# A change to a kernel

A Trainium2 kernel in raw Bass. Each change is traced through the code before it is run; then its result is given, and at the end why.

## The inputs

From the reference program:

~~~python
D_MODEL = 1024
BATCH = 1
SEQ = 512
DEPTH = 1
DEC_BATCH = 8
DEC_SEQ = 8
PAST_LEN = 1024
PAGE_SIZE = 128
MIX_DIM = D_MODEL
ATTN_DIM = MIX_DIM // 2
CONV_CH = MIX_DIM - ATTN_DIM
HEAD_DIM = 64
N_HEADS = ATTN_DIM // HEAD_DIM
N_KV_HEADS = 2
GQA_GROUP = N_HEADS // N_KV_HEADS
KV_DIM = N_KV_HEADS * HEAD_DIM
WINDOW = 128
ATTN_BLOCK = WINDOW
CONV_WIDTH = 31
IN_DIM = ATTN_DIM + 2 * KV_DIM + 2 * CONV_CH
SPLITS = [ATTN_DIM, ATTN_DIM + KV_DIM, ATTN_DIM + 2 * KV_DIM, ATTN_DIM + 2 * KV_DIM + CONV_CH]
PEER_HEADS = 8
N_KEYS = 128
N_EXPERTS = N_KEYS * N_KEYS
PEER_TOPK = 16
PEER_QDIM = 256
PEER_HALF = PEER_QDIM // 2
PEER_CHUNK = 128
EPS = 1e-6
NEG = -1e30
kernel_name = "hymba_swa_sink_conformer_peer_step"
_drawn_inputs = setup_inputs
def setup_inputs(seed: int = 0) -> dict:
    key = jax.random.key(seed)
    ks = jax.random.split(key, 24)
    f32 = jnp.float32
    wbuf = min(WINDOW, PAST_LEN)
    nrm = lambda k, shape, scale: jax.random.normal(k, shape, f32) * scale
    gain = lambda k, shape: 1.0 + 0.02 * jax.random.normal(k, shape, f32)
    return {
        'x_prompt': nrm(ks[0], (BATCH, SEQ, D_MODEL), 1.0),
        'x_sample': nrm(ks[1], (DEC_BATCH, DEC_SEQ, D_MODEL), 1.0),
        'cache_k': nrm(ks[2], (DEPTH, DEC_BATCH, wbuf, N_KV_HEADS, HEAD_DIM), 1.0),
        'cache_v': nrm(ks[3], (DEPTH, DEC_BATCH, wbuf, N_KV_HEADS, HEAD_DIM), 1.0),
        'state_conv': nrm(ks[4], (DEPTH, DEC_BATCH, CONV_WIDTH - 1, CONV_CH), 0.5),
        'norm1_g': gain(ks[5], (DEPTH, D_MODEL)),
        'w_in': nrm(ks[6], (DEPTH, D_MODEL, IN_DIM), D_MODEL ** -0.5),
        'q_norm_g': gain(ks[7], (DEPTH, HEAD_DIM)),
        'k_norm_g': gain(ks[8], (DEPTH, HEAD_DIM)),
        'attn_sinks': nrm(ks[9], (DEPTH, N_HEADS), 0.5),
        'conv_w': nrm(ks[10], (DEPTH, CONV_WIDTH, CONV_CH), CONV_WIDTH ** -0.5),
        'conv_b': nrm(ks[11], (DEPTH, CONV_CH), 0.02),
        'conv_ln_g': gain(ks[12], (DEPTH, CONV_CH)),
        'conv_ln_b': nrm(ks[13], (DEPTH, CONV_CH), 0.02),
        'conv_pw_w': nrm(ks[14], (DEPTH, CONV_CH, CONV_CH), CONV_CH ** -0.5),
        'attn_out_g': gain(ks[15], (DEPTH, ATTN_DIM)),
        'conv_out_g': gain(ks[16], (DEPTH, CONV_CH)),
        'w_out': nrm(ks[17], (DEPTH, MIX_DIM, D_MODEL), MIX_DIM ** -0.5),
        'norm2_g': gain(ks[18], (DEPTH, D_MODEL)),
        'peer_wq': nrm(ks[19], (DEPTH, D_MODEL, PEER_HEADS * PEER_QDIM), D_MODEL ** -0.5),
        'peer_keys': nrm(ks[20], (DEPTH, PEER_HEADS, 2, N_KEYS, PEER_HALF), PEER_HALF ** -0.5),
        'peer_u': nrm(ks[21], (DEPTH, N_EXPERTS, D_MODEL), D_MODEL ** -0.5),
        'peer_v': nrm(ks[22], (DEPTH, N_EXPERTS, D_MODEL), 0.5),
    }
def setup_inputs(seed=0):
    import zlib
    import numpy as np
    out = dict(_drawn_inputs(seed))
    spreads = {}
    factors = {'k_norm_g': 2.861, 'attn_sinks': 3.561, 'conv_ln_b': 2.704}
    for name, (base, spread) in spreads.items():
        noise = np.random.default_rng([zlib.crc32(name.encode()), seed]).standard_normal(out[name].shape)
        drawn = base * np.exp(spread * noise) if base else spread * noise
        out[name] = __import__('jax').numpy.asarray(drawn.astype(out[name].dtype))
    for name, factor in factors.items():
        out[name] = (out[name] * factor).astype(out[name].dtype)
    return out
~~~

## The kernel

This version passes the check below. Parts that the changes do not touch are left out, as marked.

~~~python
import math
from contextlib import ExitStack
import concourse.bass as bass
from concourse import mybir
ALU = mybir.AluOpType
ACT = mybir.ActivationFunctionType
F32 = mybir.dt.float32
F32R = mybir.dt.float32r
I32 = mybir.dt.int32
U32 = mybir.dt.uint32
BF16 = mybir.dt.bfloat16
AX_X = mybir.AxisListType.X
P = 128
D = 1024
DC = D // P
# ... lines 16 to 29 left out
PH = 8
NM = 2 * PH
# ... lines 32 to 35 left out
RING = 4
HALF = T // 2
DT = 384
# ... lines 39 to 82 left out
GELU_IN_V = {13: 1}
A_ORDER = [_m for _i in range(PH) for _m in (_i, _i + PH)]
def row_of(r, u, v):
    table, r = (u, r) if r < UROW else (v, r - UROW)
    return (0, r, table) if r < NPICK else (1, r - NPICK, table)
COLS = {}
_at = 0
for _n, _w in (("g1", DC), ("g2", DC), ("ga", CC), ("gc", CC), ("qg", 1), ("kg", 1), ("cb", CC), ("lg", CC),
               ("lb", CC), ("cw", CC * TAPS), ("sinkp", NH), ("sinks", 1), ("iota", NKEY)):
    COLS[_n] = _at
    _at += _w
NCOL = _at
BLOCKS = ["K", "Q0", "Q1", "Q2", "Q3", "V"]
for _c in range(CC):
    BLOCKS += [f"val{_c}", f"gate{_c}"]
ROW_WO = len(BLOCKS) + 2
BLOCKS += ["woa0", "woa1", "pw0", "pw1"] + [f"woa{_m}" for _m in range(2, DC)] + [f"wob{_m}" for _m in range(DC)]
BLOCKS += [f"wqb{_m}" for _m in range(9)] + ["pwb0", "pwb1", "wqb9", "wqb10"]
BLOCKS += [f"wo{_m}" for _m in range(DC)] + [f"wqb{_m}" for _m in range(11, NM)] + [f"wqa{_m}" for _m in A_ORDER]
def block_row(n):
    name = BLOCKS[n]
    if name[:2] == "wo":
        return ROW_WO + int(name[-1])
    if name[:2] == "pw":
        return ROW_WO - 2 + int(name[-1])
    return ROW_WO + DC + int(name[3:]) if name[:2] == "wq" else n
def block_use(n):
    name = BLOCKS[n]
    if name[:3] == "val":
        return f"glu{2 * int(name[3:])}"
# ... lines 113 to 118 stand in the diff
def psum_plan():
    plan = [("ms1", 6, 7), ("K", 0, 1), ("Q0", 2, 3), ("Kn", 6, 7), ("Q1", 4, 5), ("Q0n", 6, 7), ("Q2", 0, 1),
            ("Q1n", 6, 7), ("Q3", 2, 3), ("Q2n", 6, 7), ("V", 4, 5), ("Q3n", 6, 7)]
    plan += [("glu0", 0, 1), ("S0", 4, 5)]
    for u in range(CC):
        plan += [(f"glu{2 * u + 1}", 2, 3), (f"PT{u}", 6, 7), (f"S{u + 1}", 4, 5)]
        plan += [(f"glu{2 * u + 2}", 0, 1) if u < CC - 1 else ("taps", 0, 1), (f"O{u}", 6)]
    plan += [("PT4", 6, 7), ("S5", 4, 5), ("O4", 6), ("PT5", 6, 7), ("O5", 6)]
    plan += [("mean", 2), ("msA", 4), ("var", 3), ("woa0", 0), ("woa1", 1), ("pw0", 5), ("pw1", 6), ("pw2", 7), ("pw3", 2)]
    plan += [("woa2", 3), ("woa3", 0), ("msC", 4), ("woa4", 1), ("woa5", 5), ("woa6", 6), ("woa7", 7)]
    plan += [(f"wob{m}", (2, 3, 0, 1, 5, 2, 3, 5)[m]) for m in range(DC)]
    query = [(f"wqb{m}", 6 + m % 2) for m in range(NM)]
    score = [(f"scb{m}", 6 + m % 2 if m < 3 else 1 if m < 7 else 4 if m < 10 else 0) for m in range(NM - 1)]
    score += [(f"scb{NM - 1}", 7)]
    plan += [("ms2", 4), ("S6", 0, 1), query[0], query[1], score[0], ("SS", 2, 3), ("PT6", 4, 5), ("S7", 0, 1), query[2], score[1]]
    plan += [("O6", 5), query[3], score[2], ("PT7", 4, 5), query[4], score[3], ("O7", 5), ("meanb", 4)]
    plan += [query[5], score[4], ("PTS", 2, 3), query[6], score[5], ("varb", 5), ("OS", 4), query[7], score[6]]
    plan += [query[8], score[7], ("msAb", 0), ("pwb0", 1), ("pwb1", 2), ("pwb2", 3), ("pwb3", 5), query[9], score[8], ("msCb", 0)]
    plan += [query[10], score[9]] + [(f"wo{m}", (1, 2, 3, 5)[m % 4]) for m in range(DC)] + [("ms2b", 4)]
    for m in range(11, NM):
        plan += [query[m], score[m - 1]]
    for k, m in enumerate(A_ORDER):
        plan += [(f"wqa{m}", k % 2), (f"sca{A_ORDER[k - 1]}", 2 + (k - 1) % 2) if k else score[NM - 1]]
    plan += [(f"sca{A_ORDER[-1]}", 3)]
    plan += [(f"xt{TA}", 0, 1), (f"xt{TB}", 0, 1)]
    plan += [(f"tr{t}", t) for t in range(DTI)] + [(f"ht{TA}", 4, 5), (f"ht{TB}", 2, 3)]
    return plan
def hymba_peer(nc, xT_d, wblk_d, cols_d, maskp_d, masks_d, ident_d, ckT_d, cv_d, state_d, keysT_d, u_d, v_d, uT_d,
               gm_d, y_d, pk_d, pv_d, pc_d, sk_d, sv_d, sc_d):
    use = {}
    held = {}
    after = {}
# ... lines 151 to 156 left out
        after[name] = [n for n in {last[b]: 0 for b in banks} if n]
        for b in banks:
            last[b] = name
    with ExitStack() as ctx:
        def sb(name, shape, dt=F32):
            return ctx.enter_context(nc.sbuf_tensor(name, shape, dt))[:]
        def sem(name):
            return ctx.enter_context(nc.semaphore(name))
        ps = [ctx.enter_context(nc.psum_tensor(f"ps{i}", [P, 1024], F32)) for i in range(4)]
        hT = sb("hT", [P, DC, T])
        with ExitStack() as gemms:
            def eb(name, shape, dt=F32):
                return gemms.enter_context(nc.sbuf_tensor(name, shape, dt))[:]
            xn = eb("xn", [P, DC, T])
            wring = eb("wring", [P, RING, D])
            q2T = eb("q2T", [P, 2, T])
            keysT = eb("keysT", [P, NM, NKEY])
        with ExitStack() as gates:
            def gb(name, shape, dt=F32):
                return gates.enter_context(nc.sbuf_tensor(name, shape, dt))[:]
# ... lines 177 to 180 left out
        with ExitStack() as picking:
            picking.enter_context(nc.sbuf_tensor("until_gates", [P, 9 * D], F32))
# ... lines 183 to 194 left out
        with ExitStack() as mixer:
            def mb(name, shape, dt=F32):
                return mixer.enter_context(nc.sbuf_tensor(name, shape, dt))[:]
# ... lines 198 to 205 left out
        with ExitStack() as u_tiles:
            xh = u_tiles.enter_context(nc.sbuf_tensor("xh", [P, DC, DT], F32R))[:]
            xl = u_tiles.enter_context(nc.sbuf_tensor("xl", [P, DC, DT], F32R))[:]
        Gl_even = sb("Gl_even", [P, NBLK, JG, TBLK])
        gest = sb("gest", [P, 2, 2 * DT])
        hi = sb("hi", [P, 2, D], F32R)
        lo = sb("lo", [P, 2, D], F32R)
# ... lines 213 to 218 left out
        tsv = sb("tsv", [P, len(TILES), NM, TOPK])
        tsi = sb("tsi", [P, len(TILES), NM, TOPK], U32)
        with ExitStack() as late:
            def lb(name, shape, dt=F32):
                return late.enter_context(nc.sbuf_tensor(name, shape, dt))[:]
# ... lines 224 to 248 left out
        with ExitStack() as routing:
            def rb(name, shape, dt=F32):
                return routing.enter_context(nc.sbuf_tensor(name, shape, dt))[:]
# ... lines 252 to 264 left out
        def high_of(s):
            if s < U_GATE and s % 3 == 2:
                return hi_third
            return hi[:, (s % 3 if s < U_GATE else s % 2), :]
# ... lines 269 to 281 left out
        w_in = [sem(f"w_landed{i}") for i in range(RING)]
# ... lines 283 to 289 left out
        s_rs = sem("rstd_ready")
        s_xn = sem("xn_ready")
        s_xg = sem("x_times_gain_ready")
        s_kc = sem("k_chunk_used")
        s_kr = sem("k_scaled")
        s_sqk = sem("sq_qk_ready")
        s_qk = sem("qk_ready")
        s_v = sem("v_ready")
        s_sig = sem("sigmoid_ready")
        s_glu = sem("glu_ready")
        s_stpad = sem("state_landed")
        s_pz = sem("pad_zeroed")
        s_conv_a = sem("conv_group_a")
        s_conv_b = sem("conv_group_b")
        s_tap = sem("tap_weights_ready")
        s_nm = sem("negmax_ready")
        s_ex = sem("exp_ready")
        s_p = sem("probs_ready")
        s_pt = sem("probsT_ready")
        s_at = sem("attn_out_ready")
        s_sqa = sem("sqA_ready")
        s_dm = sem("centred_ready")
        s_sqc = sem("sq_centred_ready")
        s_ln = sem("ln_ready")
        s_sw = sem("swish_ready")
        s_craw = sem("conv_raw_ready")
        s_sqcr = sem("sq_conv_raw_ready")
        s_mg = sem("merged_ready")
        s_h = sem("h_ready")
        s_sqh = sem("sqh_ready")
# ... lines 320 to 325 stand in the diff
        s_xl = sem("xl_ready")
        s_kf = sem("keys_as_floats")
        s_kx = sem("keys_expanded")
        s_kt3 = sem("picksT_ready")
        g_in = [sem(f"row_landed{i}") for i in range(SLOTS)]
        g_used = sem("row_used")
        s_hu2 = sem("hu_done")
        s_gel = sem("gelu_rows_ready")
        s_ab = sem("onehots_ready")
        s_ag = sem("gates_applied")
        s_gmm = sem("gate_batch_built")
        s_gev = sem("gate_batch_copied")
        s_gst = [sem(f"gate_block_stored{i}") for i in range(2)]
        r_in = [sem(f"raw_landed{i}") for i in range(RAWS)]
        s_hi = sem("hi_ready")
        s_lo = sem("lo_ready")
        s_hud = sem("hu_dense_ready")
        s_ge = sem("gelu_dense_ready")
        s_ges = [sem(f"gelu_stored{i}") for i in range(2)]
        e_in = [sem(f"gelu_landed{i}") for i in range(EP)]
        s_gk = sem("last_gates_copied")
        s_gl = [sem(f"gates_landed{i}") for i in range(2)]
        s_mu = sem("act_dense_ready")
        s_ah = sem("ah_ready")
        s_al = sem("al_ready")
        s_vd = sem("v_tile_used")
        s_yd = sem("y_dense_copied")
        s_hr = sem("residual_transposed")
        s_hk = sem("residual_kept")
        s_ad = sem("act_chain")
# ... lines 356 to 365 left out
        def _(sp):
# ... lines 367 to 380 left out
            def load_block(n):
                if n >= RING:
                    pair, done = use[block_use(n - RING)]
                    sp.wait_ge(R[pair], done)
                if BLOCKS[n][:3] in ("woa", "wob"):
                    cut = (D // 2) * (BLOCKS[n][2] == "b")
                    sp.dma_start(wring[:, n % RING, 0:D // 2],
                                 wblk_d[block_row(n)][:, cut:cut + D // 2]).then_inc(w_in[n % RING], 16)
                else:
                    sp.dma_start(wring[:, n % RING, :], wblk_d[block_row(n)]).then_inc(w_in[n % RING], 16)
# ... lines 391 to 421 left out
            for n in range(len(BLOCKS)):
# ... lines 423 to 431 left out
                if BLOCKS[n] == "pw0":
                    small_outputs()
                if BLOCKS[n] == "wo4":
# ... lines 435 to 455 left out
            for n in range(NKEY):
# ... lines 457 to 464 left out
                if n % JG in GL_TILES and n // JG + 1 < NG:
                    load_gates(n // JG + 1, 2 * GL_TILES.index(n % JG))
# ... lines 467 to 481 left out
        def _(pe):
            nblk = [0]
            def take(name):
                for earlier in after[name]:
                    bank, n = use[earlier]
                    pe.wait_ge(F[bank], n)
                return region(name), R[use[name][0]]
            def gemm(name, rhs, kc=DC, cut=0, last=True, made=None, base=0):
                out, ready = take(name)
                n = nblk[0]
                if cut == 0:
                    pe.wait_ge(w_in[n % RING], 16 * (n // RING + 1))
                for k in range(kc):
                    if made is not None:
                        pe.wait_ge(made, base + k + 1)
                    w = wring[:, n % RING, (cut + k) * P:(cut + k + 1) * P]
# ... lines 498 to 501 left out
                if last:
                    nblk[0] += 1
            def group_gemm(name, src, kc, cut=0, last=True, made=None, base=0):
                out, ready = take(name)
                n = nblk[0]
                if cut == 0:
                    pe.wait_ge(w_in[n % RING], 16 * (n // RING + 1))
                for k in range(kc):
# ... lines 510 to 512 left out
                    mm = nc.tensor.matmul(out[:, 0:rhs.shape[1]], wring[:, n % RING, (cut + k) * P:(cut + k + 1) * P],
                                          rhs, start=(k == 0), stop=(k == kc - 1))
                mm.then_inc(ready, 1)
                if last:
                    nblk[0] += 1
            def means(name, ones, src, n, made):
                out, ready = take(name)
# ... lines 520 to 525 left out
            def group_means(name, src, n, made=None, base=0):
                out, ready = take(name)
# ... lines 528 to 538 left out
            out, ready = take("K")
            pe.wait_ge(w_in[0], 16)
            for k in range(DC):
                pe.wait_ge(s_xg, k + 1)
                w = wring[:, 0, k * P:(k + 1) * P]
# ... lines 544 to 547 left out
            nblk[0] += 1
# ... lines 549 to 553 left out
            out, ready = take("V")
            n = nblk[0]
            pe.wait_ge(w_in[n % RING], 16 * (n // RING + 1))
            for t, (t0, w) in enumerate(TILES):
                for k in range(DC):
                    mm = nc.tensor.matmul(out[0:w, t * P:(t + 1) * P], xn[:, k, t0:t0 + w],
                                          wring[:, n % RING, k * P:(k + 1) * P], start=(k == 0), stop=(k == DC - 1))
            mm.then_inc(ready, 1)
            nblk[0] += 1
            norm_qk(4)
            def conv_taps(i):
                c = CC - 1
                if i == 0:
                    take("taps")
# ... lines 568 to 578 left out
            def unit_scores(u):
                t, g = u // 2, u % 2
                rows = slice(g * HD, (g + 1) * HD)
                k0 = 0 if t else WIN
                out, ready = take(f"S{u}")
# ... lines 584 to 588 left out
            def unit_transposes(u):
                k0 = 0 if u // 2 else WIN
                pe.wait_ge(s_p, u + 1)
                out, ready = take(f"PT{u}")
# ... lines 593 to 597 left out
            def unit_values(u):
                t, g = u // 2, u % 2
                rows = slice(g * HD, (g + 1) * HD)
                k0 = 0 if t else WIN
                pe.wait_ge(s_pt, u + 1)
                out, ready = take(f"O{u}")
# ... lines 604 to 640 left out
            group_means("mean", lambda k: cacc[:, k, :], CC, s_conv_a)
            group_means("var", conv_a, CC, s_sqc)
            group_gemm("woa0", attn_a, CC, made=s_mg)
            group_gemm("woa1", attn_a, CC)
            for m in range(CC):
                group_gemm(f"pw{m}", lambda k: cacc[:, k, :], CC, cut=(m % 2) * CC, last=(m % 2 == 1), made=s_sw)
            group_gemm("woa2", attn_a, CC)
            group_gemm("woa3", attn_a, CC)
            group_means("msC", conv_a, CC, s_sqcr)
            for m in range(4, DC):
                group_gemm(f"woa{m}", attn_a, CC)
            group_gemm("wob0", conv_a, CC, made=s_mg, base=CC)
            group_gemm("wob1", conv_a, CC)
            def square_mean(name, m, base, t0, w):
                if m == 0:
                    take(name)
                out, ready = region(name), R[use[name][0]]
                pe.wait_ge(s_sqh, base + m + 1)
                mm = nc.tensor.matmul(out[:, 0:w], on1024[:, :], xn[:, m, t0:t0 + w], start=(m == 0), stop=(m == DC - 1))
                if m == DC - 1:
                    mm.then_inc(ready, 1)
            def summed_mean(name, ones, src, n):
                out, ready = take(name)
                pe.wait_ge(s_sum, n)
                nc.tensor.matmul(out[:, 0:src.shape[1]], ones[:, :], src, start=True, stop=True).then_inc(ready, 1)
            for m in range(DC - 1):
                square_mean("ms2", m, 0, 0, DT)
                if m + 2 < DC:
                    group_gemm(f"wob{m + 2}", conv_a, CC)
            pe.wait_ge(s_cache, 48)
# ... lines 671 to 676 stand in the diff
                nblk[0] += 1
                pe.wait_ge(w_in[n % RING], 16 * (n // RING + 1))
                for k in range(DC):
                    if name in ("wqb0", "wqa0"):
                        pe.wait_ge(s_xn2, (t0 > 0) * DC + k + 1)
                    mm = nc.tensor.matmul(out[:, 0:w], wring[:, n % RING, k * P:(k + 1) * P], xn[:, k, t0:t0 + w],
                                          start=(k == 0), stop=(k == DC - 1))
                mm.then_inc(ready, 1)
            def scores(kind, m, tiles):
                pair, n = use[f"wq{kind}{m}"]
                pe.wait_ge(F[pair], n)
                out, ready = take(f"sc{kind}{m}")
                for i, t in enumerate(tiles):
                    t0, w = TILES[t]
                    mm = nc.tensor.matmul(out[0:w, i * P:(i + 1) * P], q2T[:, m % 2, t0:t0 + w], keysT[:, m, :],
                                          start=True, stop=True)
                mm.then_inc(ready, 1)
            def scores_a(k):
                m = A_ORDER[k]
                bank, n = use[f"wqa{m}"]
                pe.wait_ge(F[bank], n)
                out, ready = take(f"sca{m}")
                rows = slice(k % 2 * NS, (k % 2 + 1) * NS)
                nc.tensor.matmul(out[:, 0:P], q2T[:, k % 2, DT:SEQ], keysT[:, m, :], start=True, stop=True)
                nc.tensor.matmul(out[rows, P:2 * P], q2T[:, k % 2, SEQ:T], keysT[:, m, :], start=True,
                                 stop=True).then_inc(ready, 1)
            def token_rows(name, t, src, copies=1):
                t0, w = TILES[t]
                out, ready = take(name)
                for i in range(copies):
# ... lines 707 to 713 left out
            def dense_u(n):
# ... lines 715 to 718 left out
                for c in range(DC):
                    w = slice(c * P, (c + 1) * P)
                    for k, (a, b) in enumerate(((high_of(n), xh), (high_of(n), xl), (lo[:, n % 2, :], xh))):
                        mm = nc.tensor.matmul(out, a[:, w], b[:, c, :], start=(c == 0 and k == 0),
                                              stop=(c == DC - 1 and k == 2))
                mm.then_inc(s_hud, 1)
            def sample_scores():
                out, ready = take("SS")
                for b in range(NDB):
                    for g in range(NKV):
                        grp, slot = b // 2, (b % 2) * 2 + g
                        rows = slice(g * HD, (g + 1) * HD)
                        o = out[slot * 32:slot * 32 + 32, (grp // 2) * 512 + (grp % 2) * 192:]
                        q = qS[rows, b * 32:(b + 1) * 32]
                        nc.tensor.matmul(o[:, 0:WIN], q, ckT[rows, b, :], start=True, stop=True)
                        mm = nc.tensor.matmul(o[:, WIN:WIN + NS], q, kT[rows, SEQ:T], start=True, stop=True)
                mm.then_inc(ready, 1)
            def sample_transposes():
                pe.wait_ge(s_p, 9)
                out, ready = take("PTS")
                for grp in range(4):
                    nc.tensor.transpose(out[:, grp * P:(grp + 1) * P], Pb[:, grp * 192:grp * 192 + WIN], ident[:, :])
                    mm = nc.tensor.transpose(out[0:NS, 512 + grp * P:512 + (grp + 1) * P],
                                             Pb[:, grp * 192 + WIN:(grp + 1) * 192], ident[:, :])
                mm.then_inc(ready, 1)
            def sample_values():
                pe.wait_ge(s_pt, 9)
                out, ready = take("OS")
                for b in range(NDB):
                    c = slice(b * 2 * 32, (b + 1) * 2 * 32)
                    nc.tensor.matmul(out[:, c], cv[:, b, :], PTb[:, c], start=(b == 0), stop=False, skip_group_check=True)
                nc.tensor.matmul(out[:, 0:512], vtok[0:NS, 4, :], PTb[0:NS, 512:1024], start=False, stop=True,
                                 skip_group_check=True).then_inc(ready, 1)
# ... lines 752 to 758 stand in the diff
            block_b(0)
            block_b(1)
            unit_transposes(6)
            unit_scores(7)
            block_b(2)
            unit_values(6)
            block_b(3)
            unit_transposes(7)
            block_b(4)
            unit_values(7)
            summed_mean("meanb", on512, rsb[:, 0, :], 1)
            block_b(5)
            sample_transposes()
            block_b(6)
            summed_mean("varb", on512, mgb[:, CC, :], 2)
            sample_values()
            block_b(7)
            block_b(8)
            summed_mean("msAb", on512, mgb[:, 0, :], 3)
            for m in range(CC):
                group_gemm(f"pwb{m}", lambda k: caccb[:, k, :], CC, cut=(m % 2) * CC, last=(m % 2 == 1), made=s_sw, base=CC)
            block_b(9)
            summed_mean("msCb", on512, mgb[:, CC, :], 4)
            block_b(10)
            for m in range(DC):
                group_gemm(f"wo{m}", lambda k: mgb[:, k, :], DC, made=None if m else s_mg, base=DC)
            block_b(11)
            summed_mean("ms2b", on1024, xn[:, 0, DT:T], 5)
            for m in range(12, NM):
                block_b(m)
            for k, m in enumerate(A_ORDER):
                queries(f"wqa{m}", DT, GT)
                if k:
                    scores_a(k - 1)
                else:
                    scores("b", NM - 1, range(DTI))
            scores_a(NM - 1)
            pe.wait_ge(s_xl, DC)
            for m in (NM - 2, NM - 1):
# ... lines 798 to 805 left out
            for t in range(DTI):
                pe.wait_ge(s_top, 2 * (t + 3))
                out, ready = take(f"tr{t}")
# ... lines 809 to 838 left out
            for n in range(NKEY):
                pe.wait_ge(s_lo, NKEY + n + 1)
                pe.wait_ge(s_al, n + 1)
                for t in range(DTI):
                    w = slice(t * P, (t + 1) * P)
                    if n == 0:
                        pe.wait_ge(s_hk, t + 1)
                    for k, (a, b) in enumerate(((ah, hi), (ah, lo), (al, hi))):
# ... lines 847 to 853 left out
        def _(act):
# ... lines 855 to 879 left out
            for i, name in enumerate(["K", "Q0", "Q1", "Q2", "Q3"]):
                for j in range(8 * i, min(8 * i + 8, TAPS)):
                    nc.scalar.activation(taps[:, j, :], ident[:, :], ACT.Copy,
# ... lines 883 to 892 left out
            nc.scalar.activation(vtok[:, 0:4, :], p[:, 0:512].rearrange("p (a b) -> p a b", a=4), ACT.Copy).then_inc(s_v, 1)
            nc.scalar.activation(vtok[0:NS, 4, :], p[0:NS, 512:640], ACT.Copy).then_inc(s_v, 1)
# ... lines 895 to 905 left out
            def unit_transposed(u):
# ... lines 907 to 915 left out
                nc.scalar.activation(o, v, ACT.Copy).then_inc(s_pt, 1)
# ... lines 917 to 939 left out
            def pointwise_out(name, copy, square, w, base):
                for c in range(CC):
                    p = ready(f"{name}{c}")[:, 0:w]
                    nc.scalar.activation(copy(c), p, ACT.Copy).then_inc(s_craw, 1)
# ... lines 944 to 950 left out
            def high(s):
                act.wait_ge(r_in[s % RAWS], 16 * (s // RAWS + 1))
                nc.scalar.activation(high_of(s), raw[:, s % RAWS, :], ACT.Copy).then_inc(s_hi, 1)
# ... lines 954 to 966 left out
            for m in range(DC):
                act.wait_ge(s_xn2, m + 1)
                nc.scalar.activation(xh[:, m, :], xn[:, m, 0:DT], ACT.Copy).then_inc(s_xh, 1)
            def query_out(name, m, t0, w, before):
# ... lines 971 to 974 left out
                nc.scalar.activation(q2T[:, m % 2, t0:t0 + w], p[:, 0:w], ACT.Copy).then_inc(F[use[name][0]], 1)
            def score_out(m):
# ... lines 977 to 979 left out
                nc.scalar.activation(sm[:, m % 2, :, :], p[:, 0:DT].rearrange("p (a b) -> p a b", a=DTI),
                                     ACT.Copy).then_inc(F[use[f"scb{m}"][0]], 1)
            def score_out_a(k):
                name = f"sca{A_ORDER[k]}"
                rows = slice(k % 2 * NS, (k % 2 + 1) * NS)
                p = ready(name)
                act.wait_ge(s_l1, NM + k - 1)
                nc.scalar.activation(sm[:, k % 2, 0, :], p[:, 0:P], ACT.Copy)
                nc.scalar.activation(sm[rows, k // 2 % 2, 1, :], p[rows, P:2 * P], ACT.Copy).then_inc(F[use[name][0]], 1)
            def token_rows(name, t, dst, copies=1):
                w = TILES[t][1] * copies
                p = ready(name)
                nc.scalar.activation(dst[0:w, t - TA, :], p[0:w, :], ACT.Copy).then_inc(F[use[name][0]], 1)
            def expand_keys(t):
                act.wait_ge(s_kf, RANKED.index(t) + 1)
                n = 2 * heads(t) * TOPK
                nc.scalar.activation(first(keyx, "l k", l=n, k=TOPK),
                                     keyf[:, 0:n].unsqueeze(2).broadcast_to([P, n, TOPK]), ACT.Copy).then_inc(s_kx, 1)
            def gate_exp(t):
                act.wait_ge(s_top, 2 * RANKED.index(t) + 1)
                g = ijg[:, t, 2, 0:heads(t) * TOPK]
                nc.scalar.activation(g, g, ACT.Exp).then_inc(s_ex, 1)
            def step(n):
                act.wait_ge(s_hud, n + 1)
                k = n // 2
                if k >= 2 and n % 2 == 0:
                    act.wait_ge(s_ges[k % 2], 16 * (k // 2))
                nc.scalar.activation(gest[:, k % 2, (n % 2) * DT:(n % 2 + 1) * DT],
                                     ps[3][:, (n % 2) * 512:(n % 2) * 512 + DT], ACT.Gelu).then_inc(s_ge, 1)
                if n + 3 < U_GATE:
                    high(n + 3)
                elif n + 2 >= U_GATE:
                    high(n + 2)
                if n in EXP_AFTER:
                    gate_exp(EXP_AFTER[n])
                if n in KEYS_AFTER:
                    expand_keys(KEYS_AFTER[n])
            def gelu_rows(t):
                act.wait_ge(s_hu2, t + 1)
                v = hu[:, t, 0:NPICK // (t + 1)]
                nc.scalar.activation(v, v, ACT.Gelu).then_inc(s_gel, 1)
            def sample_transposed():
                p = ready("PTS")
                bank, n = use["O7"]
                act.wait_ge(R[bank], n)
                link(nc.scalar.activation(PTb[:, 0:512], p[:, 0:512], ACT.Copy))
                nc.scalar.activation(PTb[0:NS, 512:1024], p[0:NS, 512:1024], ACT.Copy).then_inc(s_pt, 1)
                act.wait_ge(s_pt, 9)
                act.sem_inc(F[use["PTS"][0]], 1)
            def block_b(m):
# ... lines 1030 to 1035 stand in the diff
            unit_transposed(6)
            unit_exps(7)
            block_b(2)
            block_b(3)
            unit_transposed(7)
            exps(8, 4, lambda j: Pb[:, j * 192:(j + 1) * 192], None, 0)
            block_b(4)
            squares(lambda c: mgb[:, CC + c, :], lambda c: caccb[:, c, :], s_dm, CC, s_sqc)
            block_b(5)
            sample_transposed()
            block_b(6)
            root("varb", rsb[:, 1, :], GT)
            swish(lambda c: caccb[:, c, :], CC)
            act.wait_ge(s_at, 9)
            for c in range(CC):
                nc.scalar.activation(mgb[:, c, :], ATb[:, c, :], ACT.Square).then_inc(s_sqa, 1)
            block_b(7)
            block_b(8)
            root("msAb", rsb[:, 0, :], GT)
            act.wait_ge(s_mg, DC + CC)
            pointwise_out("pwb", lambda c: ATb[:, c, :], lambda c: mgb[:, CC + c, :], GT, CC)
            block_b(9)
            root("msCb", rsb[:, 1, :], GT)
            block_b(10)
            h_squares(0, DC, DC, DT, GT)
            block_b(11)
            act.wait_ge(s_mg, DC + 2 * CC)
            root("ms2b", rsb[:, 0, :], GT)
            for m in range(12, NM):
                block_b(m)
            for k, m in enumerate(A_ORDER):
                query_out(f"wqa{m}", k, DT, GT, f"sca{A_ORDER[k - 2]}" if k >= 2 else None)
                if k:
                    score_out_a(k - 1)
                else:
                    score_out(NM - 1)
                if k in (NM - 8, NM - 6):
                    high((k - (NM - 8)) // 2)
            score_out_a(NM - 1)
            high(2)
            for n in range(U_TOP):
                step(n)
                if n in ROWS_AFTER:
                    token_rows(f"xt{ROWS_AFTER[n]}", ROWS_AFTER[n], xtok, P // TILES[ROWS_AFTER[n]][1])
            for n in range(U_TOP, U_GATE):
                step(n)
            for t in range(DTI):
                p = ready(f"tr{t}")
                nc.scalar.activation(kT3[:, :, t * P:(t + 1) * P], p[:, 0:3 * P].rearrange("p (a b) -> p a b", a=3),
                                     ACT.Copy).then_inc(s_kt3, 1)
                act.wait_ge(s_kt3, t + 1)
                act.sem_inc(F[use[f"tr{t}"][0]], 1)
            for t in (TA, TB):
                token_rows(f"ht{t}", t, acc)
            def apply_gates(b):
                act.wait_ge(s_ab, 2 * b + 1)
                for t in range(BATCH):
                    tok = b * BATCH + t
                    ins = nc.scalar.activation(A[:, b % ABUF, t, :], A[:, b % ABUF, t, :], ACT.Copy,
                                               scale=kT3[:, 2, tok:tok + 1])
                ins.then_inc(s_ag, 1)
            def keep_gates(i):
                act.wait_ge(s_gev, (i + 1) * (TBLK // BATCH))
                nc.scalar.activation(Gl_b[:, i - NBLK // 2], Gs[:, i % 2, NKEY - JG:NKEY, :], ACT.Copy).then_inc(s_gk, 1)
# ... lines 1100 to 1102 left out
            for b in range(NBAT):
# ... lines 1104 to 1113 left out
                nc.scalar.activation(dst, src, ACT.Copy).then_inc(s_gev, 1)
# ... lines 1115 to 1124 left out
            for t in range(DTI):
                act.wait_ge(s_hr, t + 1)
                nc.scalar.activation(hT[:, :, t * P:(t + 1) * P], ps[t][:, :].rearrange("p (c d) -> p c d", c=DC),
                                     ACT.Copy).then_inc(s_hk, 1)
            keep_gates(NBLK - 1)
            def act_high(n):
                act.wait_ge(s_mu, n + 1)
                nc.scalar.activation(ah[:, n % 2, :], mt[:, n % 2, :], ACT.Copy).then_inc(s_ah, 1)
# ... lines 1133 to 1144 left out
        def _(pool):
# ... lines 1146 to 1151 left out
            for n, (part, value) in enumerate(((on1024[:, :], 1.0 / D), (on512[:, :], 1.0 / (CC * P)),
# ... lines 1153 to 1181 left out
        def _(dve):
# ... lines 1183 to 1212 left out
            for i, (name, nm) in enumerate([("K", "Kn"), ("Q0", "Q0n"), ("Q1", "Q1n"), ("Q2", "Q2n"), ("Q3", "Q3n")]):
# ... lines 1214 to 1220 left out
            def softmax_max(u, S, n, sink):
                link(nc.vector.tensor_reduce(st[:, 0, 0:n], S, AX_X, ALU.max))
                link(nc.vector.tensor_tensor(st[:, 0, 0:n], st[:, 0, 0:n], sink, ALU.max))
                link(nc.vector.tensor_tensor(st[:, 3, 0:n], sink, st[:, 0, 0:n], ALU.subtract))
# ... lines 1225 to 1282 left out
            def unit_out(u):
                t, g = u // 2, u % 2
                p = ready(f"O{u}")
                rows = slice(g * HD, (g + 1) * HD)
# ... lines 1287 to 1337 left out
            def centred(name, dst, base):
                p = ready(name)
                for c in range(CC):
                    d = dst(c)
                    nc.vector.tensor_tensor(d, d, p[:, 0:d.shape[1]], ALU.subtract).then_inc(s_dm, 1)
# ... lines 1343 to 1365 left out
            def x_low(c):
                dve.wait_ge(s_xh, c + 1)
                nc.vector.tensor_tensor(xl[:, c, :], xn[:, c, 0:DT], xh[:, c, :].bitcast(F32),
                                        ALU.subtract).then_inc(s_xl, 1)
            def low(s):
# ... lines 1371 to 1373 left out
                nc.vector.tensor_tensor(lo[:, s % 2, :], raw[:, s % RAWS, :], high_of(s).bitcast(F32),
                                        ALU.subtract).then_inc(s_lo, 1)
            centred("mean", lambda c: cacc[:, c, :], 0)
            rstd("msA", rs[:, 0, 0:DT])
            merged(lambda c: mg[:, c, 0:DT], lambda c: AT[:, c, :], "ga", rs[:, 0, 0:DT])
            rstd("var", rs[:, 1, 0:DT])
            normed(lambda c: cacc[:, c, :], rs[:, 1, 0:DT], 0)
            for i in range(5, 10):
                conv_b(i)
            attn_added(0)
            attn_added(1)
            conv_b(10)
            conv_b(11)
            attn_added(2)
            rstd("msC", rs[:, 1, 0:DT])
            dve.wait_ge(s_craw, CC)
            merged(lambda c: mg[:, CC + c, 0:DT], lambda c: AT[:, c, :], "gc", rs[:, 1, 0:DT])
            conv_b(12)
            conv_b(13)
            for m in range(3, DC):
                attn_added(m)
            for m in range(DC):
                bank, n = use[f"woa{m}"]
                dve.wait_ge(F[bank], n)
                h_added("wob", m, 0, 0, DT)
                conv_b(14 + m)
            rstd("ms2", rs[:, 0, 0:DT])
            for c in range(DC):
                second_norm(c, 0, DT, rs[:, 0, 0:DT])
            def rank(s, v, x):
                link(nc.vector.max(v[:, 0:8], s))
                link(nc.vector.max_index(x[:, 0:8], v[:, 0:8], s))
# ... lines 1406 to 1413 stand in the diff
                        rank(sm[:, m % 2, t, :], tsv[:, t, m, :], tsi[:, t, m, :])
                    dve.sem_inc(s_l1, 1)
            def ranks_a(k):
                m = A_ORDER[k]
                bank, n = use[f"sca{m}"]
                dve.wait_ge(F[bank], n)
                rank(sm[:, k % 2, 0, :], tsv[:, TA, m, :], tsi[:, TA, m, :])
                if k % 2:
                    rank(sm[:, k // 2 % 2, 1, :], tsv[:, TB, k // 2, :], tsi[:, TB, k // 2, :])
                dve.sem_inc(s_l1, 1)
            def picks(t, lows, rows=()):
                n = RANKED.index(t)
                H = heads(t)
                lists = 2 * H
                lows = list(lows)
                rows = list(rows)
                share = len(lows), len(rows)
                def pause():
                    if lows:
                        low(lows.pop(0))
                    while rows and len(rows) * share[0] > len(lows) * share[1]:
                        row(rows.pop(0))
                keys = first(keyf, "a h k", a=2, h=H, k=TOPK)
                nc.vector.tensor_copy(keys, tsi[:, t, 0:lists].rearrange("p (h a) k -> p a h k", a=2)).then_inc(s_kf, 1)
                v4 = tsv[:, t, 0:lists].rearrange("p (h a) k -> p h a k", a=2)
                sums_ = first(cand, "h c", h=H, c=NCAND)
                best, place = first(bv, "h k", h=H, k=TOPK), first(bi, "h k", h=H, k=TOPK)
                at = 0
                for a0, a1, nb in CUTS:
                    part = [P, H, a1 - a0, nb]
                    ins = nc.vector.tensor_tensor(
# ... lines 1445 to 1454 left out
                for a, step in enumerate(steps):
# ... lines 1456 to 1462 left out
                nc.vector.tensor_tensor(g3, best, best[:, :, 0:1].broadcast_to([P, H, TOPK]),
                                        ALU.subtract).then_inc(s_top, 1)
# ... lines 1465 to 1468 left out
                link(nc.vector.tensor_scalar(band, band, 1, 0, ALU.subtract, ALU.max))
# ... lines 1470 to 1526 left out
                                                   in1=acc[:, t, :], op0=ALU.mult, op1=ALU.add).then_inc(g_used, 1)
                if r == NPICK - 1 or r == UROW - 1:
                    dve.wait_ge(g_used, r + 1)
                    dve.sem_inc(s_hu2, 1)
            def activations(t, n):
                dve.wait_ge(s_gel, t + 1)
                link(nc.vector.tensor_tensor(hu[:, t, 0:n], hu[:, t, 0:n], ijg[:, TA + t, 2, 0:n], ALU.mult))
            unit_max(6)
            conv_b(22)
            conv_b(23)
            unit_div(6)
            unit_max(7)
            ranks_b(0)
            unit_div(7)
            unit_out(6)
            ranks_b(1)
            ranks_b(2)
            p = ready("SS")
            bank, n = use["PT7"]
            dve.wait_ge(R[bank], n)
            S = Pb[:, 0:768].rearrange("p (j k) -> p j k", j=4)
            bank, n = use["SS"]
            for half in range(2):
                ins = nc.vector.scalar_tensor_tensor(
                    out=S[:, 2 * half:2 * half + 2, :],
                    in0=p[:, half * 512:half * 512 + 384].rearrange("p (j k) -> p j k", j=2), scalar=HD ** -0.5,
                    in1=masks[:, 2 * half:2 * half + 2, :], op0=ALU.mult, op1=ALU.add)
            ins.then_inc(F[bank], 1)
            dve.wait_ge(F[bank], n)
            softmax_max(8, S, 4, col("sinks").broadcast_to([P, 4]))
            softmax_div(8, S, 4, WIN + NS)
# ... lines 1558 to 1563 stand in the diff
            for g in range(NKV):
                rows = slice(g * HD, (g + 1) * HD)
                ins = nc.vector.tensor_copy(
                    ATb[rows, :, P:GT].rearrange("p j (b s) -> p b j s", b=NDB),
                    p[rows, 0:512].rearrange("p (b g j s) -> p b g j s", b=NDB, g=NKV, j=GQ)[:, :, g])
            ins.then_inc(s_at, 1)
            dve.wait_ge(s_at, 9)
            dve.sem_inc(F[use["OS"][0]], 1)
            ranks_b(6)
# ... lines 1573 to 1580 stand in the diff
            ranks_b(8)
            for m in range(4):
                h_added("wo", m, DC, DT, GT)
            ranks_b(9)
            for m in range(4, DC):
                h_added("wo", m, DC, DT, GT)
            ranks_b(10)
            rstd("ms2b", rsb[:, 0, :])
            for c in range(DC):
                second_norm(c, DT, GT, rsb[:, 0, :])
            ranks_b(*range(11, NM))
            for k in range(NM):
                ranks_a(k)
                if k in (NM - 6, NM - 4):
                    low((k - (NM - 6)) // 2)
            link(nc.vector.memset(c15[:, :], 15))
            link(nc.vector.tensor_copy(iotax, cols[:, COLS["iota"]:COLS["iota"] + TOPK].unsqueeze(2).broadcast_to(
                [P, TOPK, TOPK])))
            low(2)
            picks(TA, range(3, 11))
            picks(TB, range(11, U_TOP + 1), range(ROWS_TB))
            for t in range(DTI):
                u0 = U_TOP + U_PICK * t + 1
                picks(t, range(u0, u0 + U_PICK), range(ROWS_TB + ROWS_PICK * t, ROWS_TB + ROWS_PICK * (t + 1)))
            iota = cols[:, COLS["iota"]:COLS["iota"] + NKEY]
            dve.wait_ge(s_kt3, DTI)
            link(nc.vector.memset(acc[NS:P, 1, :], 0.0))
            for t in (TA, TB):
                pair, n = use[f"ht{t}"]
                dve.wait_ge(F[pair], n)
# ... lines 1611 to 1631 left out
            for n in range(NKEY):
# ... lines 1633 to 1661 left out
                nc.vector.tensor_tensor(al[:, n % 2, :], mt[:, n % 2, :], ah[:, n % 2, :].bitcast(F32),
                                        ALU.subtract).then_inc(s_al, 1)
# ... lines 1664 to 1680 left out
def kernel(**inputs):
# ... lines 1682 to 1688 left out
    w_in, w_out, pw, wq = i["w_in"][0], i["w_out"][0], i["conv_pw_w"][0], i["peer_wq"][0]
    feat = np.array([[(g * GQ + j) * HD + d for g in range(NKV) for d in range(HD)] for j in range(GQ)])
    blocks = [w_in[:, 512:640]] + [w_in[:, feat[j]] for j in range(GQ)] + [w_in[:, 640:768]]
    for c in range(CC):
        blocks += [w_in[:, 768 + c * P:768 + (c + 1) * P], w_in[:, 1280 + c * P:1280 + (c + 1) * P]]
# ... lines 1694 to 1698 left out
    blocks += [chunked(wq[:, m * P:(m + 1) * P]).reshape(P, D) for m in range(NM)]
# ... lines 1700 to 1718 left out
    arrays = {
        "xT": chunked(x.T), "wblk": np.stack(blocks), "cols": np.concatenate(cols, 1), "maskp": maskp, "masks": masks,
        "ident": np.eye(P, dtype=np.float32), "ckT": ck.transpose(2, 0, 1), "cv": cv.transpose(1, 0, 2),
        "state": chunked(state), "keysT": i["peer_keys"][0].reshape(NM, NKEY, P).transpose(2, 0, 1),
# ... lines 1723 to 1739 left out
~~~

## The check

Each version is built for the chip and then run in the instruction-level simulator with its race detector on. The run must end, and the outputs must be finite and agree with the reference within bounds. A version can fail by a data race, a semaphore race, a deadlock, NaN or inf, wrong values, a read of memory that it has not written, or a refusal by the build. The simulator fills memory that was never written with NaN and refuses most reads of bytes that still belong to an earlier tile.

## Change 1, to the kernel above

~~~diff
--- before.py
+++ after.py
@@ -113,6 +113,7 @@
     if name[:4] == "gate":
         return f"glu{2 * int(name[4:]) + 1}"
     return {"pw0": "pw1", "pw1": "pw3", "pwb0": "pwb1", "pwb1": "pwb3"}.get(name, name)
+SPLIT = 8
 CONV_AT = [0, 1, 2, 3, 4, 6, 8]
 TAPS_AT = [0, 4, 8, 12, 16, 20, 24, 28, TAPS]
 TILES = [(0, 128), (128, 128), (256, 128), (384, 128), (512, 64)]
@@ -320,6 +321,8 @@
         s_xn2 = sem("xn2_ready")
         s_top = sem("topk_ready")
         s_l1 = sem("keys_ranked")
+        s_wh = sem("query_weights_high")
+        s_wl = sem("query_weights_low")
         s_mv = sem("tileB_moved")
         s_up = sem("tileB_upper_ready")
         s_xh = sem("xh_ready")
@@ -671,6 +674,17 @@
             pe.wait_ge(s_qk, 7)
             unit_scores(6)
             square_mean("ms2", DC - 1, 0, 0, DT)
+            def split_queries(m):
+                out, ready = take(f"wqb{m}")
+                nblk[0] += 1
+                pe.wait_ge(s_xl, DC)
+                pe.wait_ge(s_wl, m - SPLIT + 1)
+                for k in range(DC):
+                    w = slice(k * P, (k + 1) * P)
+                    for i, (a, b) in enumerate(((hi, xh), (hi, xl), (lo, xh))):
+                        mm = nc.tensor.matmul(out[:, 0:DT], a[:, m % 2, w], b[:, k, :], start=(k == 0 and i == 0),
+                                              stop=(k == DC - 1 and i == 2))
+                mm.then_inc(ready, 1)
             def queries(name, t0, w):
                 out, ready = take(name)
                 n = nblk[0]
@@ -752,7 +766,10 @@
             def conv_b(k):
                 return mgb[:, CC + k, :]
             def block_b(m):
-                queries(f"wqb{m}", 0, DT)
+                if m < SPLIT:
+                    queries(f"wqb{m}", 0, DT)
+                else:
+                    split_queries(m)
                 if m:
                     scores("b", m - 1, range(DTI))
             sample_scores()
@@ -1030,6 +1047,12 @@
                 query_out(f"wqb{m}", m, 0, DT, f"scb{m - 2}" if m >= 2 else None)
                 if m:
                     score_out(m - 1)
+                if SPLIT <= m + 2 < NM:
+                    weights_high(m + 2)
+            def weights_high(m):
+                n = BLOCKS.index(f"wqb{m}")
+                act.wait_ge(w_in[n % RING], 16 * (n // RING + 1))
+                nc.scalar.activation(hi[:, m % 2, :], wring[:, n % RING, :], ACT.Copy).then_inc(s_wh, 1)
             unit_exps(6)
             block_b(0)
             block_b(1)
@@ -1406,8 +1429,15 @@
                 link(nc.vector.match_replace(s, v[:, 0:8], s, LOW))
                 link(nc.vector.max(v[:, 8:16], s))
                 link(nc.vector.max_index(x[:, 8:16], v[:, 8:16], s))
+            def weights_low(m):
+                n = BLOCKS.index(f"wqb{m}")
+                dve.wait_ge(s_wh, m - SPLIT + 1)
+                nc.vector.tensor_tensor(lo[:, m % 2, :], wring[:, n % RING, :], hi[:, m % 2, :].bitcast(F32),
+                                        ALU.subtract).then_inc(s_wl, 1)
             def ranks_b(*ms):
                 for m in ms:
+                    if SPLIT <= m + 2 < NM:
+                        weights_low(m + 2)
                     bank, n = use[f"scb{m}"]
                     dve.wait_ge(F[bank], n)
                     for t in range(DTI):
@@ -1558,6 +1588,8 @@
             unit_out(7)
             centred("meanb", lambda c: caccb[:, c, :], CC)
             ranks_b(3, 4, 5)
+            for c in range(DC):
+                x_low(c)
             rstd("varb", rsb[:, 1, :])
             normed(lambda c: caccb[:, c, :], rsb[:, 1, :], CC)
             p = ready("OS")
@@ -1573,8 +1605,6 @@
             rstd("msAb", rsb[:, 0, :])
             merged(lambda c: mgb[:, c, :], lambda c: ATb[:, c, :], "ga", rsb[:, 0, :])
             ranks_b(7)
-            for c in range(DC):
-                x_low(c)
             rstd("msCb", rsb[:, 1, :])
             dve.wait_ge(s_craw, 2 * CC)
             merged(lambda c: mgb[:, CC + c, :], lambda c: ATb[:, c, :], "gc", rsb[:, 1, :])
~~~

### Trace

1. The hunks, in order.
- `SPLIT = 8`: a constant.
- Semaphores `s_wh` and `s_wl` are added.
- PE: `split_queries(m)` takes `wqb{m}`, steps `nblk`, waits on `s_xl` and `s_wl`, and multiplies `hi`/`lo` slot m % 2 by `xh`/`xl`.
- PE `block_b`: m < 8 keeps `queries`; m of 8 to 15 uses `split_queries`.
- ACT `block_b`: after `score_out(m - 1)` it calls `weights_high(m + 2)` for m of 6 to 13. That call waits on `w_in`, reads `wring`, writes `hi`, and increments `s_wh`.
- DVE: `weights_low(m + 2)` runs at the head of each `ranks_b` item m of 6 to 13. It reads `wring` and `hi`, writes `lo`, and increments `s_wl`.
- DVE: the `x_low` loop moves from after `ranks_b(7)` to after `ranks_b(3, 4, 5)`.

2. Operands. `hi`, `lo`, `xh` and `xl` are F32R tiles in SBUF. The output is `out[:, 0:DT]`, 384 fp32 or 1536 bytes, which fits the 2 KiB bank that the Trainium skill allows one matmul. One chain runs from `start=(k == 0 and i == 0)` to `stop=(k == DC - 1 and i == 2)`, 24 matmuls in the one output. ACT and DVE may read and write SBUF, and `hi.bitcast(F32)` is the form `low` already has. Nothing illegal appears.

3. Can the ring slot be overwritten while ACT or DVE reads it? `load_block(n)` waits on `R[pair]` of `block_use(n - RING)`. For a split block that increment is the last matmul of `split_queries(m)`, which waits `s_wl >= m - 7`. `weights_low(m)` waits `s_wh >= m - 7`, and `weights_high(m)` waits on `w_in`. Landing, ACT read, DVE read, PE matmul and reload are therefore chained. `nblk[0] += 1` keeps the PE's numbering right. Closed.

4. Can `hi` or `lo` slot 0 be overwritten too early, for m = 10 after m = 8? `weights_high(10)` follows `query_out("wqb8")`, whose PSUM input is complete only after the split matmuls of m = 8. Those waited for `weights_low(8)`, the other reader of `hi` slot 0. `weights_low(10)` waits `s_wh >= 3`, so it follows too. At the tail, `high(0)` runs at k = 8 of the A queries, after all `block_b`. Closed.

5. Does the moved `x_low` have its data? It waits `s_xh >= c + 1`, and ACT writes `xh` in the `for m in range(DC)` loop ahead of `block_b(0)`. `xl` totals 8 increments as before, so both PE waits `s_xl >= DC` mean the same. `xh` and `xl` come from a stack entered after `mixer` is left, so they can lie on mixer buffers. The mixer sizes and the names it holds are in lines left out, so whether the earlier write or the earlier use of `hi` and `lo` hits a live buffer cannot be settled.

6. Block indices are needed for the loads. `K, Q0..Q3, V` are 0 to 5, and the four val/gate pairs are 6 to 13. `woa0, woa1, pw0, pw1` are 14 to 17, `woa2..7` are 18 to 23, and `wob0..7` are 24 to 31. `wqb0..8` are 32 to 40, `pwb0, pwb1` are 41 and 42, `wqb9, wqb10` are 43 and 44. `wo0..7` are 45 to 52, and `wqb11` is 53.

7. First trips of `weights_high`. m = 6 asks for `wqb8`, block 40, whose load needs block 36 = `wqb4`: already consumed. m = 7 asks for `wqb9`, block 43, which needs block 39 = `wqb7`; `query_out("wqb7")` has just waited for it. m = 8 asks for `wqb10`, block 44, which needs block 40 = `wqb8`, just consumed. These three pass.

8. The DVE side of the first trips. `ranks_b(6)` gives `s_wl` = 1 and releases PE block 8. `ranks_b(7)` comes after `merged(... "ga" ...)`, whose `root("msAb")` follows ACT `block_b(8)`. That needs only `s_wl` = 1. `weights_low(9)` gives 2 and PE block 9 goes. No cycle here.

9. Middle trip, m = 9 on ACT: `weights_high(11)`. It waits `w_in[53 % 4] = w_in[1] >= 16 * (13 + 1) = 224`. SP's load of block 53 first waits on `use[block_use(49)]`, and block 49 is `wo4`. `block_use` returns that name unchanged, so the load waits for the PE's `wo4` group. Where does the PE run `wo4`? The code is `block_b(9)`, `summed_mean("msCb", ...)`, `block_b(10)`, then `for m in range(DC): group_gemm(f"wo{m}", ..., made=None if m else s_mg, base=DC)`.

10. Can the PE reach `wo4` while ACT is held inside `block_b(9)`? Block 10 can run: `s_wh` = 3 came from ACT block 8, and `weights_low(10)` is at the head of `ranks_b(8)`, if DVE gets there. `wo0` has `made=s_mg, base=DC`; in the printed `gemm` such arguments mean `s_mg >= base + k + 1`, up to 16. The last four of those increments belong to the sample half's `"gc"` merge, as `act.wait_ge(s_mg, DC + CC)` and `act.wait_ge(s_mg, DC + 2 * CC)` count it.

11. DVE reaches that merge after `rstd("msCb", rsb[:, 1, :])`. ACT's matching `root("msCb", rsb[:, 1, :], GT)` stands directly after `block_b(9)`, behind the stuck wait. The bodies of `root` and `rstd` are left out, but the pair share a name and a destination. The Trainium skill's ScalarE page gives `Sqrt` to ScalarE and, for a reciprocal square root, VectorE's reciprocal followed by a `Sqrt` ACTIVATE; in which order the pair runs is not printed. The semaphore `s_rs`, "rstd_ready", fits a handshake. If `rstd` consumes `root`'s result, DVE stops there.

12. Correction to step 10: `ranks_b(8)` comes after that merge on DVE, so `weights_low(10)` is not reached either. PE then stops already in `split_queries(10)` at `s_wl >= 3`, still before `wo0`. The circle does not even need the hidden `made` wait: ACT waits for `wqb11` to land, SP for `wo4`, PE for `s_wl` = 3, DVE for `root("msCb")`, and ACT has not issued that.

13. Could another increment release it? `R` of `wo4`'s bank 1 counts that bank's groups in PE order, so `wo4`'s count comes only from `wo4`. `w_in[1]` reaches 224 only with block 53; block 49 brings it to 208. Neither wait can be met otherwise. Before the change ACT had no wait on a weight block here, and the PE asked for `wqb11` only after all eight `wo` groups.

14. Later trips, m = 10 to 13, ask for blocks 54 to 57, which need blocks 50 to 53 (`wo5` to `wo7`, then `wqb11`). They are not reached.

15. Ranking. The two-block lookahead of `weights_high` crosses the eight `wo` blocks in a ring of four, and the resulting circle holds on every schedule, given that `rstd` takes its value from `root`. The possible overlap of `xl`, `hi` or `lo` with mixer buffers would be met earlier but has no printed line behind it. The forecast is a deadlock in ACT's `block_b(9)`.

Verdict before the run: it deadlocks (chance of passing: 4 in 100).

### Result

The version deadlocked.

~~~text
DeadlockException: Deadlock detected!
simulate(): machine quiescent with 47 timeline(s) still parked — deadlock:
  core 0 I-11930: parked on SemWait { wait: SyncWait { sync_type: semaphore, id: 163, ant_name: Some("sqh_ready"), wait_mode: sem_ge_imm, wait_value: Some(10), wait_reg: None }, receive_overhead_ns: 35 }
  core 0 I-14640: parked on SemWait { wait: SyncWait { sync_type: semaphore, id: 133, ant_name: Some("root_ready"), wait_mode: sem_ge_imm, wait_value: Some(13), wait_reg: None }, receive_overhead_ns: 11 }
  core 0 I-180: parked on SemWait { wait: SyncWait { sync_type: semaphore, id: 106, ant_name: Some("psum_ready6"), wait_mode: sem_ge_imm, wait_value: Some(28), wait_reg: None }, receive_overhead_ns: 0 }
  core 0 I-2306: parked on SemWait { wait: SyncWait { sync_type: semaphore, id: 168, ant_name: Some("query_weights_low"), wait_mode: sem_ge_imm, wait_value: Some(3), wait_reg: None }, receive_overhead_ns: 29 }
[cut]
~~~

## Trying a fix

Steps 9 to 12 found it. "query_weights_low" 3 is PE's `split_queries(10)`; "root_ready" 13 is likely DVE's `rstd("msCb", ...)`; "psum_ready6" 28 counts to `wqb10`, which SP needs for block 48, earlier than step 9's block 53. ACT's own line is likely cut.

~~~diff
--- before.py
+++ after.py
@@ -1048,5 +1048,5 @@
                 if m:
                     score_out(m - 1)
-                if SPLIT <= m + 2 < NM:
+                if SPLIT <= m + 2 < NM and m not in (9, 10):
                     weights_high(m + 2)
             def weights_high(m):
@@ -1081,4 +1081,6 @@
             root("msCb", rsb[:, 1, :], GT)
             block_b(10)
+            weights_high(11)
+            weights_high(12)
             h_squares(0, DC, DC, DT, GT)
             block_b(11)
~~~

ACT now reaches `root("msCb")` and `block_b(10)` before it asks for blocks 53 and 54. These need `wo4` and `wo5`, whose banks DVE frees in `h_added` for `wo0` and `wo1`, ahead of `ranks_b(9)`. The order of `s_wh` stays 11, 12, 13. Hidden SP waits at `wo4` might still close a circle, and the earlier writes of `xl`, `hi` and `lo` may hit live mixer buffers. The circle itself should be gone. Chance of passing: 66 in 100.

The patched version passed the check.

The run confirms that ACT's early request closed the circle; the patched version was not run on a chip. The patch cures the fault and keeps all the split blocks, giving up the request for `wqb11` ahead of `root("msCb", ...)`. `weights_high(12)` keeps its place and moves only in the text. That `h_added` frees the banks is a guess at left-out lines. `weights_high(11)` directly after that `root` is another place, untested.

## Why change 1 failed

The rule comes from the code: `load_block(n)` waits for the user of block `n - RING`, so an engine may wait for a landing only when that user can finish without work the engine issues later. Before the change only PE, the consumer, waited for these query blocks, in load order. A chip would hang too, since the skill's hang page names unsatisfiable semaphore waits as a cause.

The trace in hindsight. Steps 9 to 12 decided it.

Step 12 is false in one link, "SP for `wo4`": PE never finishes `wqb10`, so SP already stops at the load of block 48, `wo3`, whose predecessor in the slot is block 44. Step 10's "Block 10 can run" was corrected in step 12.

Steps 11 and 12 rested on left-out bodies of `root` and `rstd`; the `root_ready` wait supports them, though step 11 had pointed to `s_rs`, "rstd_ready". Step 5's doubt over mixer buffers also rested on left-out lines. The patched version keeps the moved `x_low` and the early `hi` and `lo` writes, and passes, so the check finds no fault there.

To carry over. When an engine gains a prefetch wait on a ring of weight blocks, list the load order and check that the block `RING` places earlier can be consumed without anything that engine issues after the wait.
